# A change to a kernel

A Trainium2 kernel in Tile. Each change is traced through the code before it is run; then its result is given, and at the end why.

## The inputs

From the reference program:

~~~python
D_MODEL = 1024
BATCH = 1
SEQ = 512
DEPTH = 2
DA_HEADS = 4
DA_QK_DIM = 64
DA_V_DIM = 2 * DA_QK_DIM
DA_ROT_DIM = DA_QK_DIM // 4
ROPE_THETA = 500000.0
Q_BLOCK = 128
RET_HEADS = 4
RET_QK_DIM = 32
RET_V_DIM = 2 * RET_QK_DIM
RET_THETA = 10000.0
RET_CHUNK = 128
POOL_GROUPS = 4
POOL_DIM = 64
POOL_WINDOWS = (2, 4, 8, 16)
DA_WIDTH = DA_HEADS * DA_V_DIM
RET_WIDTH = RET_HEADS * RET_V_DIM
POOL_WIDTH = POOL_GROUPS * POOL_DIM
MIX_WIDTH = DA_WIDTH + RET_WIDTH + POOL_WIDTH
SPLIT_SIZES = (DA_HEADS * 2 * DA_QK_DIM, DA_HEADS * 2 * DA_QK_DIM, DA_WIDTH,
               RET_HEADS * RET_QK_DIM, RET_HEADS * RET_QK_DIM, RET_WIDTH, RET_WIDTH,
               POOL_WIDTH)
IN_WIDTH = 2560
D_FF = 2816
CONV_WIDTH = 3
EPS = 1e-6
N_META = 16
GRID_W = 64
GLA_HEADS = 4
GLA_DK = 64
GLA_DV = 128
GLA_KEY = GLA_HEADS * GLA_DK
GLA_VAL = GLA_HEADS * GLA_DV
GLA_RANK = 16
GLA_TAU = 16.0
CHUNK = 64
ATT_HEADS = 8
ATT_KV_HEADS = 2
HEAD_DIM = 64
ATT_Q = ATT_HEADS * HEAD_DIM
def setup_inputs(seed=0):
    out = dict(first_inputs(seed))
    for name, value in second_inputs(seed + 1).items():
        if name != "x":
            out[name + "_2"] = value
    return out
def setup_inputs(seed=0):
    import zlib
    import numpy as np
    out = dict(_drawn_inputs(seed))
    spreads = {}
    factors = {'meta_tokens_2': 3.312,
     'norm_gains_2': 4.562,
     'gla_b2_2': 5.688,
     'gla_gn_2': 8.0,
     'q_norm_2': 8.0,
     'k_norm_2': 8.0,
     'b_merge_2': 8.0,
     'final_norm_2': 2.731}
    for name, (base, spread) in spreads.items():
        noise = np.random.default_rng([zlib.crc32(name.encode()), seed]).standard_normal(out[name].shape)
        drawn = base * np.exp(spread * noise) if base else spread * noise
        out[name] = __import__('jax').numpy.asarray(drawn.astype(out[name].dtype))
    for name, factor in factors.items():
        out[name] = (out[name] * factor).astype(out[name].dtype)
    return out
~~~

## The kernel

This version passes the check below. Parts that the changes do not touch are left out, as marked.

~~~python
import math
from contextlib import ExitStack
import numpy as np
import concourse.bacc as bacc
import concourse.bass as bass
import concourse.tile as tile
from concourse import mybir
from concourse._compat import with_exitstack
from concourse.bass_utils import run_bass_kernel_spmd
F32 = mybir.dt.float32
F32R = mybir.dt.float32r
BF16 = mybir.dt.bfloat16
I32 = mybir.dt.int32
AF = mybir.ActivationFunctionType
ALU = mybir.AluOpType
AX = mybir.AxisListType
PSUM = bass.MemoryType.PSUM
D = 1024
NX = 512
NMETA = 16
T2 = NX + NMETA
NK = 8
DFF = 2816
NF = DFF // 128
L = 2
EPS = 1e-6
LAM_INIT = [0.8 - 0.6 * math.exp(-0.3 * l) for l in range(L)]
V1 = 213
V2 = 48
SW8 = [i + 8 if i < 8 else (i - 8 if i < 16 else i) for i in range(32)]
SW16 = [(i + 16) % 32 for i in range(32)]
NSLOT = 63
FA = (1.5, 0.8)
FQ = 4.0
LAG = 2
PO = ()
PR = 0
NR = 5
FRL = 1.5
FRN = 2.0
VG = 3
RG = 10
FG = (2.5, 1.0)
FR = 0.0
WB = {"raw": 3, "whi": 5, "wlo": 5}
ORD = "f A0 B0 C1 D1 f E2 F2 G3"
VQ = 1
UO = ((0, 1, 2, 3),) * 3 + ((3, 2, 1, 0),)
FD = (1.3, 1.3, 1.3, 1.3, 1.3, 1.3)
MID = 4
class Net:
    def __init__(self, ctx, tc, d):
        nc = self.nc = tc.nc
        self.tc = tc
        self.d = d
        self.n = 0
        self.xp = ctx.enter_context(tc.tile_pool(name="xp", bufs=1))
        self.cp = ctx.enter_context(tc.tile_pool(name="cp", bufs=1))
        self.sp = ctx.enter_context(tc.tile_pool(name="sp", bufs=NSLOT))
        self.mp = ctx.enter_context(tc.tile_pool(name="mp", bufs=24))
        self.qp = ctx.enter_context(tc.tile_pool(name="qp", bufs=8))
        self.wp = ctx.enter_context(tc.tile_pool(name="wp", bufs=4))
        self.pstack = ctx.enter_context(ExitStack())
        self.block = 0
        self.filler = iter(())
        self.got = {}
        self.cst = self.cp.tile([128, 144], F32, name="cst")
        self.v2 = self.cp.tile([128, 2 * V2 + 8], F32, name="v2")
        self.v1 = self.slot("v1")
        self.xt = [self.xp.tile([128, T2], F32, name=f"xt{k}") for k in range(NK)]
        nc.scalar.dma_start(self.v1[:, : 2 * V1], d["vec1"])
        nc.gpsimd.dma_start(self.cst, d["cst"])
        nc.scalar.dma_start(self.v2, d["vec2"])
        self.pre = []
        self.ident = self.cst[:, 0:128]
        self.c1024 = self.cst[:, 128:129]
        self.c128 = self.cst[:, 129:130]
        self.hm64 = self.cst[:, 130:132]
    def begin(self, srcs, T, g):
        nc = self.nc
        self.pre = [self.wload(s) for s in srcs]
        for k in range(NK):
            nc.sync.dma_start(self.xt[k][:, :NX], self.d["x"][k])
        for k in range(NK):
            nc.gpsimd.dma_start(self.xt[k][:, NX:T2], self.d["meta"][k])
        c = slice(0, T)
        xs = [self.xsplit(k, g(k), c) for k in range(NK)]
        for k in range(NK):
            self.sumsq(k, self.xt[k][:, c], c)
        return xs
    def nm(self, s):
        self.n += 1
        return f"{s}_{self.n}"
    def slot(self, name, dt=F32):
        return self.sp.tile([128, T2], dt, tag="s", name=self.nm(name))
    def small(self, name, dt=F32):
        return self.mp.tile([128, 32], dt, tag="m", name=self.nm(name))
    def sq128(self, name):
        return self.qp.tile([128, 128], F32, tag="q", name=self.nm(name))
    def psum(self, block):
        if block == self.block:
            return
        self.pstack.close()
        self.block = block
        mk = lambda n, b: self.pstack.enter_context(self.tc.tile_pool(name=n, bufs=b, space=PSUM))
        if block == 1:
            self.psF, self.psA = mk("psF", 2), mk("psA", 4)
        else:
            self.psP = mk("psP", 3)
        self.psS = mk(f"psS{block}", 2)
    def P(self, name):
        return self.psP.tile([128, 2, 512], F32, tag="P", name=self.nm(name))
    def S(self, name):
        return self.psS.tile([128, 512], F32, tag="S", name=self.nm(name))
    def F(self, name):
        return self.psF.tile([128, 512], F32, tag="F", name=self.nm(name))
    def A(self, name):
        return self.psA.tile([128, 512], F32, tag="A", name=self.nm(name))
    @staticmethod
    def flat(p):
        return p.rearrange("p a b -> p (a b)")[:, 256 : 256 + T2]
    def fill(self, us):
        while us > 0:
            c = next(self.filler, None)
            if c is None:
                return
            us -= c
    def need(self, *keys):
        for k in keys:
            while k not in self.got:
                if next(self.filler, None) is None and k not in self.got:
                    raise KeyError(k)
        r = [self.got.pop(k) for k in keys]
        return r if len(r) > 1 else r[0]
    def drain(self):
        for _ in self.filler:
            pass
    def wload(self, src):
        if self.pre:
            return self.pre.pop(0)
        nc = self.nc
        n = src.shape[-1]
        tile_ = lambda name, dt: self.wp.tile([128, 1024], dt, tag=name, name=self.nm(name), bufs=WB[name])
        raw = tile_("raw", F32)
        nc.sync.dma_start(raw[:, :n], src)
        hi, lo = tile_("whi", F32R), tile_("wlo", F32R)
        nc.scalar.activation(hi[:, :n], raw[:, :n], AF.Copy)
        nc.vector.tensor_tensor(out=lo[:, :n], in0=raw[:, :n], in1=hi[:, :n], op=ALU.subtract)
        return hi, lo
    def split(self, a, name):
        nc = self.nc
        T = a.shape[-1]
        h = self.slot(name + "h", F32R)
        l = self.slot(name + "l", F32R)
        nc.scalar.activation(h[:, :T], a, AF.Copy)
        nc.vector.tensor_tensor(out=l[:, :T], in0=a, in1=h[:, :T], op=ALU.subtract)
        return h, l
    def mm3(self, ps, w, wc, xs, T, first, last, M=128, halves=(0, 1)):
        nc = self.nc
        wh, wl = w
        xh, xl = xs
        whole = T == NX and len(halves) == 2
        for i, (a, b) in enumerate(((wh, xh), (wh, xl), (wl, xh))):
            st, sp = first and i == 0, last and i == 2
            lh = a[:, wc : wc + M]
            if whole:
                nc.tensor.matmul(ps[:M, :], lhsT=lh, rhs=b[:, :NX], start=st, stop=sp)
                continue
            for h in halves:
                c = slice(0, 256) if h == 0 else slice(256, T)
                if T == NX:
                    o = ps[:M, c]
                else:
                    o = ps[:M, 0, 256:512] if h == 0 else ps[:M, 1, 0 : T - 256]
                nc.tensor.matmul(o, lhsT=lh, rhs=b[:, c], start=st, stop=sp)
    def outs(self, n, T, name="g", tag=None):
        if self.block == 1:
            ps = [(tag or self.A)(name) for _ in range(n)]
            return [(p, p) for p in ps]
        ps = [self.P(name) for _ in range(n)]
        return [(p[:, 0, :], p[:, 0, :]) if T == NX else (p, self.flat(p)) for p in ps]
    def group(self, srcs, xs, T, ps, halves=((0, 1),), r=None):
        ws = [self.wload(c) for c in srcs]
        rb = None
        for hv in halves:
            for k in range(NK):
                for w, o in zip(ws, ps):
                    self.mm3(o[0], w, k * 128, xs[k], T, k == 0, k == NK - 1, halves=hv)
                if r is not None and hv is halves[-1] and k == MID:
                    rb = self.stats2(r, T)
        return rb
    def job(self, key, srcs, xs, T, evac, M=128):
        us = (6 * 0.113 if T == T2 else 3 * 0.216)
        res = []
        for i, src in enumerate(srcs):
            w = self.wload(src)
            p = self.outs(1, T, tag=self.block == 1 and self.F)[0]
            for k in range(NK):
                self.mm3(p[0], w, k * M, xs[k], T, k == 0, k == NK - 1, M)
                yield us
            res.append(evac(i, p[1]))
        self.got[key] = res[0] if len(res) == 1 else res
    def xsplit(self, k, g, c=slice(0, NX), dst=None):
        if g is None:
            return None
        nc = self.nc
        x = self.xt[k][:, c]
        h, l = dst or (self.slot("xh", F32R), self.slot("xl", F32R))
        nc.scalar.activation(h[:, c], x, AF.Copy, scale=g)
        nc.vector.scalar_tensor_tensor(out=l[:, c], in0=x, scalar=g, in1=h[:, c], op0=ALU.mult, op1=ALU.subtract)
        return h, l
    def sumsq(self, k, src, c):
        nc = self.nc
        if k == 0:
            if c.start == 0:
                self.acc = self.slot("acc")
            nc.scalar.activation(self.acc[:, c], src, AF.Square)
        else:
            sq = self.slot("sq")
            nc.scalar.activation(sq[:, c], src, AF.Square)
            nc.vector.tensor_tensor(out=self.acc[:, c], in0=self.acc[:, c], in1=sq[:, c], op=ALU.add)
    def finish(self, k, T, g):
        c = slice(0, T)
        r = self.xsplit(k, g, c)
        self.sumsq(k, self.xt[k][:, c], c)
        return r
    def compact(self, sq, blocks, col, ps, off=0, stride=1):
        nc = self.nc
        w = col.shape[-1]
        for b in blocks:
            n = 128 if b < 4 else NMETA
            c = off + b * stride
            nc.tensor.matmul(ps[:n, c : c + w], lhsT=sq[:, b * 128 : b * 128 + n], rhs=col, start=True, stop=True)
    def rsqrt(self, ps, blocks, w, f=None, scale=None):
        nc = self.nc
        meta = 4 in blocks
        a0, n = w * blocks[0], w * (blocks[-1] + 1)
        m0 = 4 * w
        t = self.small("rs_t")
        if meta:
            nc.gpsimd.memset(t[:, m0:n], 1.0)
        parts = [(128, blocks[0], min(blocks[-1] + 1, 4))] + ([(NMETA, 4, 5)] if meta else [])
        for p, b0, b1 in parts:
            o, i = t[:p, w * b0 : w * b1], ps[:p, w * b0 : w * b1]
            if f is not None:
                ft = f[:p, b0:b1].unsqueeze(2).to_broadcast([p, b1 - b0, w])
                o3, i3 = (v.rearrange("p (b w) -> p b w", w=w) for v in (o, i))
                nc.vector.tensor_tensor(out=o3, in0=i3, in1=ft, op=ALU.mult)
                i = o
            if scale is None:
                nc.vector.tensor_scalar(out=o, in0=i, scalar1=EPS, scalar2=None, op0=ALU.add)
            else:
                nc.vector.tensor_scalar(out=o, in0=i, scalar1=scale, scalar2=EPS, op0=ALU.mult, op1=ALU.add)
        ty = self.small("rs_y")
        t, y, a, b = t[:, a0:n], ty[:, a0:n], self.small("rs_a")[:, a0:n], self.small("rs_b")[:, a0:n]
        nc.vector.tensor_scalar(
            out=a.bitcast(I32), in0=t.bitcast(I32), scalar1=1, scalar2=None, op0=ALU.logical_shift_right
        )
# ... lines 259 to 269 left out
    def bcast(self, r, blocks, o, heads=1, stride=None, off=0, base=0):
        nc = self.nc
        stride = stride or heads
        m = 128 // heads
        for b in blocks:
            n = 128 if b < 4 else NMETA
            c = off + b * stride
            t0 = 128 * b - base
            for h in range(heads):
                nc.tensor.matmul(
                    o[m * h : m * h + m, t0 : t0 + n], lhsT=r[:n, c + h : c + h + 1].to_broadcast([n, m]),
                    rhs=self.ident[:n, :n], start=True, stop=True,
                )
    def bc_ps(self, T):
        return self.S("bc") if T == NX else self.flat(self.P("bc"))
    def stats(self, T):
        ps = self.S("ssq")
        bl = range(4 if T == NX else 5)
        self.compact(self.acc, bl, self.c1024, ps)
        return self.rsqrt(ps, bl, 1)
    def stats2(self, r, T):
        rb = self.slot("rbc")
        for bl in (range(4),) if T == NX else (range(4), (4,)):
            bc = self.S("bc")
            t0 = 128 * bl[0]
            n = min(T - t0, NX)
            self.bcast(r, bl, bc, base=t0)
            self.nc.scalar.copy(rb[:, t0 : t0 + n], bc[:, :n])
        return rb
    def mul_r(self, ps, rb, name):
        T = ps.shape[-1]
        t = self.slot(name)
        self.nc.vector.tensor_tensor(out=t[:, :T], in0=ps, in1=rb[:, :T], op=ALU.mult)
        return t
    def rope(self, t, C, Sn, mask, T, name, pool=None):
        nc = self.nc
        s = self.slot(name + "s")
        nc.vector.stream_shuffle(out=s[:, :T], in_=t[:, :T], mask=mask)
        o = self.slot(name)
        (pool or nc.vector).tensor_tensor(out=o[:, :T], in0=t[:, :T], in1=C[:, :T], op=ALU.mult)
        nc.vector.tensor_tensor(out=s[:, :T], in0=s[:, :T], in1=Sn[:, :T], op=ALU.mult)
        nc.vector.tensor_tensor(out=o[:, :T], in0=o[:, :T], in1=s[:, :T], op=ALU.add)
        return o
    def load(self, name, src, n):
        t = self.slot(name)
        self.nc.gpsimd.dma_start(t[: src.shape[0], :n], src)
        return t
    def c1(self, l, off):
        return lambda k: self.v1[:, l * V1 + off + k : l * V1 + off + k + 1]
    def evac_y(self, m, ps, c, gcol, y=None):
        nc = self.nc
        y = y or self.slot("y")
        self.sumsq(m, ps, c)
        nc.scalar.activation(y[:, c], ps, AF.Copy, scale=gcol(m))
        return y
    def out1(self, srcs, ks, ins, ys, gcol, next_g, tn):
# ... lines 326 to 329 left out
        H = (slice(0, 256), slice(256, NX))
# ... lines 331 to 362 left out
    def mixer1(self, l, xs):
        nc, d = self.nc, self.d
        wi = d["w_in"]
        T = NX
        B4 = range(4)
        V = slice(0, NX)
# ... lines 369 to 384 left out
        else:
            rb = self.group([wi[l, 0], wi[l, 1], wi[l, 4]], xs, T, ps[:3], halves=((0,), (1,)), r=r)
        r8 = self.small("r8")
        nc.vector.tensor_scalar(out=r8[:, 0:4], in0=r[:, 0:4], scalar1=0.125, scalar2=None, op0=ALU.mult)
        nc.vector.tensor_scalar(out=r8[:, 4:8], in0=r[:, 0:4], scalar1=-0.125, scalar2=None, op0=ALU.mult)
# ... lines 390 to 392 left out
        def job_vr():
            wv = [self.wload(d["w_vr"][l, c]) for c in range(2)]
            vr = [self.slot("vr") for _ in range(2)]
            for b in B4:
# ... lines 397 to 409 left out
                for j in range(2 * (b % 2)):
                    c = slice(256 * j, 256 * j + 256)
                    nc.scalar.activation(vr[b // 2][:, c], pv[:, c], AF.Copy, scale=r[:, b - 1 + j : b + j])
            self.got["vr"] = vr
        def job_u1():
            w = self.wload(wi[l, 5])
            p = self.A("u1")
            for k in range(NK):
                self.mm3(p, w, k * 128, xs[k], T, k == 0, k == NK - 1)
                yield 0.65
            self.got["u1"] = p
        def evac_g(i, p):
            g = self.mul_r(p, rb, "gr")
            nc.scalar.activation(g[:, V], g[:, V], AF.Silu)
            return g
        def job_vda():
# ... lines 426 to 439 left out
            for b in B4:
                nc.scalar.activation(vda[b][:, V], pv[b], AF.Copy, scale=r[:, b : b + 1])
            self.got["vda"] = vda
        PE_ = lambda m: nc.gpsimd if m in PO else nc.vector
# ... lines 444 to 464 left out
        def jobs():
            yield from job_u1()
            yield from job_vr()
            for h in range(5):
                if h == VG:
                    yield from self.job("g", [wi[l, 2], wi[l, 3]], xs, T, evac_g)
                if h == VQ:
                    yield from job_vda()
                if h == 4:
                    break
                yield from self.job(("qk", h), [wi[l, 6 + 2 * h], wi[l, 7 + 2 * h]], xs, T, evac_qk)
        self.filler = jobs()
        def pool_half(i, p):
# ... lines 478 to 492 left out
            for hf in range(2):
# ... lines 494 to 498 left out
                )
                tmp = self.small("pt")
                nc.vector.tensor_tensor(out=tmp[a, :16], in0=s[a, 16:32], in1=rec[a, c0 : c0 + 16], op=ALU.mult)
                nc.vector.tensor_tensor(out=pl[a, :16], in0=tmp[a, :16], in1=u[a, 16:32], op=ALU.subtract)
            return pl
        def pool_out(i, pl):
            py = self.S("py")
            nc.tensor.matmul(py, lhsT=pw[:, 128 * i : 128 * i + 128], rhs=pl[:, V], start=True, stop=True)
            yp = self.slot("yp")
            nc.scalar.activation(yp[:, V], py, AF.Copy, scale=self.c1(l, 35)(i))
            return self.split(yp[:, V], "op")
        qr = self.rope(self.mul_r(ps[0][1], rb, "qr"), crt, srt, SW16, T, "qrr")
# ... lines 511 to 513 left out
        vr = self.need("vr")
        self.fill(FR)
        po = [self.A("or") for _ in range(2)]
        osl = []
# ... lines 518 to 532 left out
        for i in range(2):
            for j in range(4):
                n = NX - 128 * j
                ph = []
                for hh in range(2):
# ... lines 538 to 545 left out
                    ph.append(p)
                self.fill(FRL)
                if pend:
                    ret_pv(*pend.pop())
                pend.append((i, j, ph))
            if i == 0:
                o_pool.append(pool_out(0, pl0))
                pl1 = pool_half(1, u1)
        self.fill(FRL)
        ret_pv(*pend.pop())
        o_pool.append(pool_out(1, pl1))
        def ret_norm(i):
# ... lines 558 to 562 left out
            nc.scalar.activation(sq[:, V], os[:, V], AF.Square)
            self.fill(FRN)
            va = self.S("va")
            self.compact(sq, B4, self.hm64, va, 0, 2)
            rv = self.rsqrt(va, B4, 2)
            self.fill(FRN)
            bc = self.S("bcr")
            self.bcast(rv, B4, bc, heads=2)
# ... lines 571 to 575 left out
        def ret_gate():
            gs = self.need("g")
            for i, os in enumerate(o_ret):
                nc.vector.tensor_tensor(out=os[:, V], in0=os[:, V], in1=gs[i][:, V], op=ALU.mult)
                o_ret[i] = mixl[4 + i] = self.split(os[:, V], "ore")
        mbf = self.cp.tile([128, 128], BF16, name=self.nm("mbf"), tag="mbf")
        ibf = self.cp.tile([128, 128], BF16, name=self.nm("ibf"), tag="ibf")
        nc.vector.tensor_copy(mbf, msk[:, :128])
        nc.vector.tensor_copy(ibf, self.ident)
        ls = self.small("ls")
        for i in range(2):
            pr = self.slot("lp")
# ... lines 588 to 590 left out
            nc.vector.reduce_sum(out=ls[:, i : i + 1], in_=pr[:, :64], axis=AX.X)
        nc.scalar.activation(ls[:, :2], ls[:, :2], AF.Exp)
        nlam = self.small("nlam")
        nc.vector.tensor_tensor(out=nlam[:, :1], in0=ls[:, 1:2], in1=ls[:, 0:1], op=ALU.subtract)
        nc.vector.tensor_scalar(
# ... lines 596 to 606 left out
        def s1(h, i):
            if i == UO[h][0]:
                qk[h] = self.need(("qk", h))
                dr[h] = self.small("dr")
            qh, kh = qk[h]
            n = 128 * (i + 1)
            qb = slice(n - 128, n)
            st = self.small("dst")
            scs = []
            for m in range(2):
# ... lines 617 to 624 left out
        def sB(h, i, st, scs):
# ... lines 626 to 630 left out
            for m in range(2):
                nc.scalar.activation(
                    p[m][:, :n], scs[m][:, :n], AF.Exp, scale=r8[:, i : i + 1], bias=st[:, 2 + m : 3 + m],
                    accum_out=st[:, 4 + m : 5 + m],
                )
# ... lines 636 to 644 left out
        def s2(h, i, p):
            n = 128 * (i + 1)
            tr = self.S("dtr")
            for j in range(i + 1):
                nc.tensor.transpose(tr[:, 128 * j : 128 * j + 128], p[:, 128 * j : 128 * j + 128], self.ident)
            return tr
        def sD(h, i, tr):
            n = 128 * (i + 1)
            at = self.slot("dat")
            nc.scalar.copy(at[:, :n], tr[:, :n])
            return at
        od = {}
        def s3(h, i, at):
            if i == UO[h][0]:
                od[h] = self.S("od"), self.small("dss")
            o, ss = od[h]
            c = slice(128 * i, 128 * i + 128)
            for j in range(i + 1):
                nc.tensor.matmul(
                    o[:, c], lhsT=at[:, 128 * j : 128 * j + 128], rhs=vda[j][:, 128 * h : 128 * h + 128],
                    start=j == 0, stop=j == i,
                )
        def s4(h, i):
# ... lines 668 to 673 left out
            for _ in range(2):
                nc.vector.tensor_tensor(out=ss[:, 0:4], in0=ss[:, 0:4], in1=r1, op=ALU.mult)
            rv = self.rsqrt(ss, B4, 1, scale=1.0 / 128)
            nc.vector.tensor_tensor(out=rv[:, 0:4], in0=rv[:, 0:4], in1=r1, op=ALU.mult)
            os = self.slot("dos")
# ... lines 679 to 683 left out
        def fin2(os):
            tr = self.S("dto")
            for b in B4:
                c = slice(128 * b, 128 * b + 128)
                nc.tensor.transpose(tr[:, c], os[:, c], self.ident)
            h, l = self.slot("odh", F32R), self.slot("odl", F32R)
            g = nlam[:, 1:2]
            nc.scalar.activation(h[:, V], tr, AF.Copy, scale=g)
            nc.vector.scalar_tensor_tensor(
                out=l[:, V], in0=tr, scalar=g, in1=h[:, V], op0=ALU.mult, op1=ALU.subtract
            )
            o_da.append((h, l))
        mixl = {6: o_pool[0], 7: o_pool[1]}
        wouts = {}
        def wo_group(ms, tag):
            p = self.outs(len(ms), T, "wo", tag)
            w = [self.wload(d["w_out"][l, m]) for m in ms]
            wouts[ms] = (p, w)
            for n, k in enumerate(worder[:7]):
                while len(o_da) <= k if k < 4 else k not in mixl:
                    yield 1e9
                src = o_da[k] if k < 4 else mixl[k]
                for j in range(len(ms)):
                    self.mm3(p[j][0], w[j], 128 * k, src, T, n == 0, False)
                    yield 0.65
        def tail_jobs(t):
            yield from t
            yield from wo_group((0, 1), self.F)
        self.filler = tail_jobs(self.filler)
        q4 = []
        N = 16
# ... lines 715 to 736 left out
        for n in range(N + 5):
            if n == RG:
                ret_gate()
            for o in ORD.split():
                if o == "f":
                    self.fill(FD[n // 4])
                else:
                    step(o[0], n - int(o[1]))
        while q4:
            fin2(q4.pop(0)[1])
        self.fill(1e8)
        for _ in wo_group((2, 3), self.A):
            pass
# ... lines 750 to 766 left out
    def mlp1(self, l, xs, next_g, tn):
        nc, d = self.nc, self.d
        V = slice(0, NX)
# ... lines 770 to 773 left out
        def conv(m):
            cs = []
            for c, u in zip((m, m + NF), pend[m]):
                o = self.slot("cc")
                nc.scalar.activation(o[:, V], u[:, 16:T2], AF.Identity, scale=w2(c), bias=cb(c))
                for s, w in ((15, w1), (14, w0)):
                    nc.vector.scalar_tensor_tensor(
# ... lines 781 to 825 left out
    def down(self, srcs, acts, T, p):
        for c in range(3):
            w = self.wload(srcs[c])
            for k in range(8 * c, min(8 * c + 8, NF)):
                self.mm3(p[0], w, 128 * (k % 8), acts[k], T, k == 0, k == NF - 1)
    def c2(self, l, off):
        return lambda k: self.v2[:, l * V2 + off + k : l * V2 + off + k + 1]
    def ffn2(self, l, f, xs, next_g, out=None):
        nc, d = self.nc, self.d
        T = NX if (l, f) == (L - 1, 1) else T2
# ... lines 836 to 902 left out
    def finals(self, out, rb, c):
        nc = self.nc
        for k in range(NK):
            y = self.slot("fy")
            nc.vector.scalar_tensor_tensor(
                out=y[:, c], in0=self.xt[k][:, c], scalar=self.v2[:, 2 * V2 + k : 2 * V2 + k + 1],
                in1=rb[:, c], op0=ALU.mult, op1=ALU.mult,
            )
            (nc.sync if k % 2 else nc.scalar).dma_start(out[k][:, c], y[:, c])
    def mixer2(self, l, xs, next_g):
        nc, d = self.nc, self.d
        last = l == L - 1
        T = T2
        TO = NX if last else T2
        B5 = range(5)
        BO = range(4 if last else 5)
        self.psum(2)
        w2 = d["w_in2"]
        PERM = lambda b: (128, b * 128) if b < 4 else (NMETA, NX)
        ropc = self.load("ropc", d["rope_ax"][0], T)
        rops = self.load("rops", d["rope_ax"][1], T)
        ps = self.outs(2, T)
        r = self.stats(T)
        rb = self.group([w2[l, 0], w2[l, 1]], xs, T, ps, r=r)
        r2 = self.small("r2")
        nc.gpsimd.memset(r2[:, 4:5], 1.0)
        nc.vector.tensor_tensor(out=r2[:, 0:4], in0=r[:, 0:4], in1=r[:, 0:4], op=ALU.mult)
        nc.vector.tensor_tensor(out=r2[:NMETA, 4:5], in0=r[:NMETA, 4:5], in1=r[:NMETA, 4:5], op=ALU.mult)
        qc, qs = self.slot("qc"), self.slot("qs")
        vc = self.c2(l, 28)
        nc.vector.tensor_scalar_mul(qc, ropc, vc(0))
        nc.vector.tensor_scalar_mul(qs, rops, vc(1))
        nc.vector.tensor_scalar_mul(ropc, ropc, vc(2))
        nc.vector.tensor_scalar_mul(rops, rops, vc(3))
        def to_tok(t, blocks):
            p = self.P("tt")
            for b in blocks:
                n, t0 = PERM(b)
                o = p[:, 0, t0 : t0 + 128] if b < 4 else p[:n, 1, :128]
                nc.tensor.transpose(o, t[:, t0 : t0 + n], self.ident)
            return p
        va = [self.slot("va") for _ in range(4)]
        vam = self.slot("vam")
        def evac_t(name):
            return lambda i, p: self.mul_r(p, rb, name)
        def evac_raw(i, p):
            t = self.slot("qx")
            nc.scalar.copy(t, p)
            return t
        def evac_lr(i, p):
            lr = self.slot("lr")
            nc.vector.tensor_tensor(out=lr[:32], in0=p[:32], in1=rb[:32], op=ALU.mult)
            nc.gpsimd.memset(lr[32:33, :], 1.0)
            return lr
        def put_v(h, t):
            p = to_tok(t, B5)
            for b in range(4):
                nc.scalar.copy(va[b][:, 128 * h : 128 * h + 128], p[:, 0, 128 * b : 128 * b + 128])
            nc.scalar.copy(vam[:NMETA, 128 * h : 128 * h + 128], p[:NMETA, 1, :128])
        def gate(i, m):
            g = self.need(("g", i, m))
            nc.scalar.activation(g[:, :TO], g[:, :TO], AF.Sigmoid, bias=self.c2(l, 32 + 8 * i)(m))
            return g
        def jobs():
            for j in range(1, 4):
                yield from self.job(("q", j), [w2[l, 2 + j]], xs, T, evac_raw)
            yield from self.job("lr", [d["w_lr"][l]], xs, T, evac_lr, M=32)
            for i in range(2):
                yield from self.job(("qa", i), [w2[l, 6 + i]], xs, T, evac_t("qa"))
                yield from self.job(("ka", i), [w2[l, 8 + i]], xs, T, evac_t("ka"))
            pend = None
            for h in range(4):
                yield from self.job("tva", [w2[l, 10 + h]], xs, T, evac_t("tva"))
                if pend:
                    put_v(*pend)
                    yield 0.6
                pend = (h, self.got.pop("tva"))
            yield from self.job(("r", 0), [w2[l, 14]], xs, TO, evac_t("ra"))
            put_v(*pend)
            self.got["v"] = True
            for h in range(1, 4):
                yield from self.job(("r", h), [w2[l, 14 + h]], xs, TO, evac_t("ra"))
            for i in (1, 0):
                for m in range(NK):
                    yield from self.job(("g", i, m), [w2[l, 18 + 8 * i + m]], xs, TO, evac_t("gg"))
            for m in range(NK):
                p = self.outs(1, TO, "pb")[0]
                w = self.wload(d["w_pab"][l, m][:, 512:])
                for k in range(4):
                    self.mm3(p[0], w, 128 * k, o_b[k], TO, k == 0, k == 3)
                    yield 0.68
                g = gate(1, m)
                nc.vector.tensor_tensor(out=g[:, :TO], in0=p[1], in1=g[:, :TO], op=ALU.mult)
                self.got[("pb", m)] = g
        self.filler = jobs()
        def qk_norm(t, name):
            sq = self.slot("qsq")
            nc.scalar.activation(sq, t, AF.Square)
            vs = self.S("qva")
            self.compact(sq, B5, self.hm64, vs, 0, 2)
            rv = self.rsqrt(vs, B5, 2, r2)
            for p, b0, b1 in ((128, 0, 4), (NMETA, 4, 5)):
                o = rv[:p, 2 * b0 : 2 * b1].rearrange("p (b w) -> p b w", w=2)
                nc.vector.tensor_tensor(
                    out=o, in0=o, in1=r[:p, b0:b1].unsqueeze(2).to_broadcast([p, b1 - b0, 2]), op=ALU.mult
                )
            return rv
        def q_ready(j, t):
            rv = qk_norm(t, "q")
            sc = self.small("qsc")
            nc.vector.tensor_scalar(out=sc[:, 0:8], in0=rv[:, 0:8], scalar1=0.125, scalar2=None, op0=ALU.mult)
            nc.vector.tensor_scalar(out=sc[:, 8:16], in0=rv[:, 0:8], scalar1=-0.125, scalar2=None, op0=ALU.mult)
            q = self.rope(t, qc, qs, SW16, T, "qxr")
            if not last:
                bc = self.S("bcm")
                self.bcast(rv, (4,), bc, heads=2, base=NX)
                nc.vector.tensor_tensor(out=mq32[:, 16 * j : 16 * j + 16], in0=q[:, NX:T2], in1=bc[:, :NMETA], op=ALU.mult)
            return q, sc
        tv = self.mul_r(ps[1][1], rb, "tv")
        k_raw = self.slot("kraw")
        nc.scalar.copy(k_raw, ps[0][1])
        t = self.filler
        self.filler = self.job(("q", 0), [w2[l, 2]], xs, T, evac_raw)
        rk = qk_norm(k_raw, "k")
        self.fill(3.0)
        bc = self.bc_ps(T)
        self.bcast(rk, B5, bc, heads=2)
        nc.vector.tensor_tensor(out=k_raw, in0=k_raw, in1=bc, op=ALU.mult)
        kx = self.rope(k_raw, ropc, rops, SW16, T, "kxr")
        self.drain()
        self.filler = t
        mq32 = None if last else self.sq128("mq32")
        qx = {0: q_ready(0, self.need(("q", 0)))}
        p = to_tok(tv, B5)
        vb, vbm = self.slot("vb"), self.sq128("vbm")
        nc.scalar.copy(vb[:, :NX], p[:, 0, :])
        nc.scalar.copy(vbm[:NMETA, :], p[:NMETA, 1, :128])
        self.fill(FQ)
        kst = []
        for hf in range(2):
            a, o = slice(64 * hf, 64 * hf + 64), slice(64 - 64 * hf, 128 - 64 * hf)
            kh, kl = self.slot("kh", F32R), self.slot("kl", F32R)
            nc.scalar.activation(kh[a], kx[a], AF.Copy)
            nc.vector.tensor_tensor(out=kl[a], in0=kx[a], in1=kh[a], op=ALU.subtract)
            nc.scalar.activation(kh[o], kx[a], AF.Copy)
            nc.scalar.activation(kl[o], kl[a], AF.Copy)
            kst.append((kh, kl))
        zero = self.sq128("zero")
        nc.gpsimd.memset(zero, 0.0)
        def q_stack(q):
            res = []
            for hf in range(2):
                a, o = slice(64 * hf, 64 * hf + 64), slice(64 - 64 * hf, 128 - 64 * hf)
                s = self.slot("qst", F32R)
                nc.scalar.activation(s[a], q[a], AF.Copy)
                nc.vector.tensor_tensor(out=s[o], in0=q[a], in1=s[a], op=ALU.subtract)
                res.append(s)
            return res
        def s1(sc, terms):
            for jj, kc in ((0, slice(0, 256)), (1, slice(256, T2))):
                o = sc[:, 0, 256:512] if jj == 0 else sc[:, 1, 0 : T2 - 256]
                ops = [(q, kk) for q, hf in terms for kk in kst[hf]]
                for i, (q, kk) in enumerate(ops):
                    nc.tensor.matmul(o, lhsT=q, rhs=kk[:, kc], start=i == 0, stop=i == len(ops) - 1)
        def softmax(sc, scale, nscale):
            st = self.small("st")
            f = self.flat(sc)
            nc.vector.reduce_max(out=st[:, 0:1], in_=f, axis=AX.X)
            nc.vector.tensor_scalar(out=st[:, 1:2], in0=st[:, 0:1], scalar1=nscale, scalar2=None, op0=ALU.mult)
            p = self.slot("pp")
            nc.scalar.activation(p, f, AF.Exp, scale=scale, bias=st[:, 1:2], accum_out=st[:, 2:3])
            nc.vector.reciprocal(out=st[:, 3:4], in_=st[:, 2:3])
            nc.vector.tensor_scalar_mul(p, p, st[:, 3:4])
            return sc, p
        def s2(sc, p):
            tr = self.S("ptr")
            for b in range(4):
                nc.tensor.transpose(tr[:, 128 * b : 128 * b + 128], p[:, 128 * b : 128 * b + 128], self.ident)
            trm = sc[:NMETA, 1, 384:512]
            nc.tensor.transpose(trm, p[:, NX:T2], self.ident)
            pt, ptm = self.slot("pt"), self.sq128("ptm")
            nc.scalar.copy(pt[:, :NX], tr)
            nc.scalar.copy(ptm[:NMETA, :], trm)
            return pt, ptm
        def s3(o, ptp, n=128):
            for b in range(5):
                for hf in range(2):
                    a = slice(64 * hf, 64 * hf + 64)
                    pt, ptm = ptp[hf]
                    c = slice(0, 128) if n == 128 else a
                    lh = vb[:, 128 * b + 64 * hf : 128 * b + 64 * hf + 64] if b < 4 else vbm[:NMETA, a]
                    rh = pt[:, 128 * b + c.start : 128 * b + c.stop] if b < 4 else ptm[:NMETA, c]
                    nc.tensor.matmul(o[a], lhsT=lh, rhs=rh, start=b == 0, stop=b == 4)
        o_b = []
        def evac_o(j, o):
            h, lo = self.slot("obh", F32R), self.slot("obl", F32R)
            nc.scalar.activation(h[:, :NX], o, AF.Copy)
            nc.vector.tensor_tensor(out=lo[:, :NX], in0=o, in1=h[:, :NX], op=ALU.subtract)
            o_b.append((h, lo))
        units = [(j, i, hf) for j in range(4) for i in range(4) for hf in range(2)]
        if not last:
            units.append("meta")
        N = len(units)
        scs, pts = {}, {}
        o_ps = None
        for n in range(N + 4):
            if n < N:
                u = units[n]
                if u == "meta":
                    ops = []
                    for hf in range(2):
                        a, o = slice(64 * hf, 64 * hf + 64), slice(64 - 64 * hf, 128 - 64 * hf)
                        t = self.slot("mq", F32R)
                        nc.vector.tensor_copy(t[:, :128], zero)
                        nc.scalar.activation(t[a, a], mq32[a, :64], AF.Copy)
                        nc.vector.tensor_tensor(out=t[o, a], in0=mq32[a, :64], in1=t[a, a], op=ALU.subtract)
                        ops.append((t[:, :128], hf))
                    scl = 0.125, -0.125
                else:
                    j, i, hf = u
                    if i == 0 and hf == 0:
                        st2 = q_stack(qx[j][0])
                    ops = [(st2[hf][:, 128 * i : 128 * i + 128], hf)]
                    c = 2 * i + hf
                    scl = qx[j][1][:, c : c + 1], qx[j][1][:, 8 + c : 9 + c]
                sc = self.P("sc")
                s1(sc, ops)
                scs[n] = softmax(sc, *scl)
                if u != "meta" and u[1:] == (1, 1) and j < 3:
                    qx[j + 1] = q_ready(j + 1, self.need(("q", j + 1)))
            if 0 <= n - 1 < N:
                pts[n - 1] = s2(*scs.pop(n - 1))
            self.fill(FA[0])
            m = n - 2
            if 0 <= m < N:
                u = units[m]
                if u == "meta":
                    om = self.S("om")
                    pt = pts.pop(m)
                    s3(om[:, :64], (pt, pt), 64)
                elif u[2] == 1:
                    j, i, _ = u
                    if i == 0:
                        o_ps = self.S("oa")
                    s3(o_ps[:, 128 * i : 128 * i + 128], (pts.pop(m - 1), pts.pop(m)))
                    if i == 3:
                        evac_o(j, o_ps)
            self.fill(FA[1])
        if not last:
            for j in range(4):
                h, lo = o_b[j]
                om_j = om[:, 16 * j : 16 * j + 16]
                nc.scalar.activation(h[:, NX:T2], om_j, AF.Copy)
                nc.vector.tensor_tensor(out=lo[:, NX:T2], in0=om_j, in1=h[:, NX:T2], op=ALU.subtract)
        cm = self.load("cm", d["gla_cm"], 288)
        w2b = self.load("w2b", d["gla_w2b"][l], 512)
        gmsk = self.slot("gmsk", I32)
        nc.gpsimd.dma_start(gmsk[:, :256], d["gla_mask"])
        lr = self.need("lr")
        gt, ab = [], []
        for b in B5:
            n, t0 = PERM(b)
            pg = self.S("pg")
            nc.tensor.matmul(pg[:n], lhsT=lr[:33, t0 : t0 + n], rhs=w2b[:33, :512], start=True, stop=True)
            g, e = self.slot("gt"), self.slot("ge")
            nc.scalar.activation(e[:n, :512], pg[:n], AF.Abs)
            nc.vector.tensor_tensor(out=g[:n, :512], in0=pg[:n], in1=e[:n, :512], op=ALU.subtract)
            gt.append(g)
            ab.append(e)
            self.fill(0.7)
        for b in B5:
            n, _ = PERM(b)
            nc.scalar.activation(ab[b][:n, :512], ab[b][:n, :512], AF.Exp, scale=-1.0)
        for b in B5:
            n, _ = PERM(b)
            nc.scalar.activation(ab[b][:n, :512], ab[b][:n, :512], AF.Ln, bias=1.0)
            nc.vector.scalar_tensor_tensor(
                out=gt[b][:n, :512], in0=gt[b][:n, :512], scalar=0.5, in1=ab[b][:n, :512], op0=ALU.mult, op1=ALU.subtract
            )
        self.fill(8.0)
        qa = [self.need(("qa", i)) for i in range(2)]
        ka = [self.need(("ka", i)) for i in range(2)]
        self.need("v")
        def v_of(b, h):
            return va[b][:, 128 * h : 128 * h + 128] if b < 4 else vam[:NMETA, 128 * h : 128 * h + 128]
        qd, kd, sm = {}, {}, {}
        seqs = [[4, 0, 1, 2, 3], [3, 2, 1, 0] if last else [3, 2, 1, 0, 4]]
        def g1(f, dr):
            ap = self.P("ga")
            af = ap.rearrange("p a b -> p (a b)")
            fc = slice(dr * 256 + f * 128, dr * 256 + f * 128 + 128)
            for b in B5:
                n, t0 = PERM(b)
                cmx = cm[:, 128 * dr : 128 * dr + 128] if b < 4 else cm[:NMETA, 256 + 16 * dr : 272 + 16 * dr]
                nc.tensor.matmul(af[:, t0 : t0 + n], lhsT=gt[b][:n, fc], rhs=cmx, start=True, stop=True)
            em = self.small("em")
            blocks = lambda t, o: t[:, :NX].rearrange("p (b t) -> p b t", b=4)[:, :, o : o + 1].rearrange("p b t -> p (b t)")
            mid, mid4 = 63 + dr, NX + 7 + dr
            nc.scalar.activation(em[:, 0:4], blocks(af, mid), AF.Exp)
            nc.scalar.activation(em[:, 4:5], af[:, mid4 : mid4 + 1], AF.Exp)
            E, Ei = self.slot("E"), self.slot("Ei")
            for e, s in ((Ei, -1.0), (E, 1.0)):
                nc.scalar.activation(e, af[:, :T2], AF.Exp, scale=s)
                nc.vector.memset(blocks(e, mid), 1.0)
                nc.vector.memset(e[:, mid4 : mid4 + 1], 1.0)
            nc.vector.tensor_tensor(out=Ei, in0=ka[f], in1=Ei, op=ALU.mult)
            e0 = 0 if dr else 127
            nc.vector.tensor_copy(em[:, 8:12], blocks(E, e0))
            em0 = NX if dr else T2 - 1
            nc.vector.tensor_copy(em[:, 12:13], E[:, em0 : em0 + 1])
            nc.vector.scalar_tensor_tensor(out=E, in0=qa[f], scalar=0.125, in1=E, op0=ALU.mult, op1=ALU.mult)
            qd[f, dr], kd[f, dr] = E, Ei
            return f, dr, em
        def g2(f, dr, em):
            bl = sorted(seqs[dr][:-1])
            p = to_tok(kd[f, dr], bl)
            tk, tkm = self.slot("kt"), None
            full = [b for b in bl if b < 4]
            c = slice(128 * full[0], 128 * full[-1] + 128)
            nc.scalar.copy(tk[:, c], p[:, 0, c])
            if 4 in bl:
                tkm = self.sq128("ktm")
                nc.scalar.copy(tkm[:NMETA, :], p[:NMETA, 1, :128])
            return f, dr, em, bl, tk, tkm
        def g3(f, dr, em, bl, tk, tkm):
            kv = self.P("kv")
            for b in bl:
                n = PERM(b)[0]
                for hh in range(2):
                    a = slice(64 * hh, 64 * hh + 64)
                    lh = tk[:, 128 * b + 64 * hh : 128 * b + 64 * hh + 64] if b < 4 else tkm[:NMETA, a]
                    o = kv[a, 0, 128 * b : 128 * b + 128] if b < 4 else kv[a, 1, :128]
                    nc.tensor.matmul(o, lhsT=lh, rhs=v_of(b, 2 * f + hh), start=True, stop=True)
            smt = self.slot("sm")
            smm = self.sq128("smm") if 4 in seqs[dr][1:] else None
            prev = None
            for c, nx in zip(seqs[dr], seqs[dr][1:]):
                kvb = kv[:, 0, 128 * c : 128 * c + 128] if c < 4 else kv[:, 1, :128]
                dst = smt[:, 128 * nx : 128 * nx + 128] if nx < 4 else smm
                if prev is not None:
                    nc.vector.tensor_tensor(out=dst, in0=prev, in1=kvb, op=ALU.add)
                    kvb = dst
                nc.vector.tensor_scalar(
                    out=dst, in0=kvb, scalar1=em[:, 8 + c : 9 + c], scalar2=em[:, nx : nx + 1],
                    op0=ALU.mult, op1=ALU.mult,
                )
                prev = dst
                sm[f, dr, nx] = dst
        combos = [(f, dr) for f in range(2) for dr in range(2)]
        a1, a2 = [], []
        for n in range(6):
            if n < 4:
                a1.append(g1(*combos[n]))
            self.fill(1.5)
            if 0 <= n - 1 < 4:
                a2.append(g2(*a1[n - 1]))
            self.fill(1.0)
            if 0 <= n - 2 < 4:
                g3(*a2[n - 2])
            self.fill(1.0)
        att = {}
        for b in BO:
            n, t0 = PERM(b)
            sc = self.P("gsc")
            for dr in range(2):
                for h in range(4):
                    f, hh = h // 2, h % 2
                    a = slice(64 * hh, 64 * hh + 64)
# ... lines 1271 to 1276 left out
            for dr in range(2):
                A = self.slot("A")
# ... lines 1279 to 1286 left out
            att[b] = A
            self.fill(1.0)
        gos, o_a = {}, []
        def g4(h):
            f, a = h // 2, slice(64 * (h % 2), 64 * (h % 2) + 64)
            op = self.P("go")
            o = lambda b: op[:, 0, 128 * b : 128 * b + 128] if b < 4 else op[:NMETA, 1, :128]
            ss = self.small("gss")
            for b in BO:
                n, t0 = PERM(b)
# ... lines 1297 to 1303 left out
            for b in BO:
                n = PERM(b)[0]
                nc.scalar.activation(self.sq128("gsq")[:n], o(b), AF.Square, accum_out=ss[:n, b : b + 1])
            rv = self.rsqrt(ss, BO, 1, scale=1.0 / 128)
            s = self.slot("gos")
            nc.vector.tensor_tensor(
# ... lines 1310 to 1331 left out
        for h in range(5):
            if h < 4:
                gos[h] = g4(h)
            self.fill(FG[0])
            if h:
                g5(h - 1, *gos.pop(h - 1))
            self.fill(FG[1])
        ys = []
        for m in range(NK):
# ... lines 1341 to 1363 left out
    def final(self, out):
        self.finals(out, self.stats2(self.stats(NX), NX), slice(0, NX))
ALL = ("m1", 0), ("f1", 0), ("m1", 1), ("f1", 1), ("f2", 0, 0), ("m2", 0), ("f2", 0, 1), ("f2", 1, 0), ("m2", 1), ("f2", 1, 1), ("end",)
# ... lines 1367 to 1407 left out
def fcol(v):
    return np.ascontiguousarray(np.asarray(v).reshape(-1, 128).T)
def chunks(w):
    *b, K, M = w.shape
    nb = len(b)
    w = w.reshape(*b, K // 128, 128, M // 128, 128)
    w = w.transpose(*range(nb), nb + 2, nb + 1, nb, nb + 3)
    return np.ascontiguousarray(w.reshape(*b, M // 128, 128, K))
def constants():
# ... lines 1417 to 1429 left out
    def table(rot, width, theta, reps):
        inv = f(theta) ** (-np.arange(0, rot, 2, dtype=f) / f(rot))
        ang = (pos[:, None] * inv[None, :].astype(f)).astype(f)
        cs, sn = np.cos(ang).astype(f).T, np.sin(ang).astype(f).T
        h = rot // 2
        C = np.ones((width, NX), f)
        S = np.zeros((width, NX), f)
        C[:h], C[h:rot] = cs, cs
        S[:h], S[h:rot] = -sn, sn
        return np.stack([np.tile(C, (reps, 1)), np.tile(S, (reps, 1))])
    c["rope_da"] = table(16, 64, 500000.0, 2)
    c["rope_ret"] = table(32, 32, 10000.0, 4)
    log_g = np.log(1.0 - 2.0 ** (-5.0 - np.arange(4)))
    dif = np.arange(NX)[None, :] - np.arange(128)[:, None]
# ... lines 1444 to 1457 left out
    colp = np.tile(np.arange(64), NX // 64).astype(f)
    C = np.ones((64, T2), f)
    S = np.zeros((64, T2), f)
# ... lines 1461 to 1465 left out
    c["rope_ax"] = np.stack([np.tile(C, (2, 1)), np.tile(S, (2, 1))])
# ... lines 1467 to 1551 left out
def kernel(**inputs):
    arrays = layout(inputs)
    nc = bacc.Bacc("TRN2", target_bir_lowering=False, num_devices=1)
    d = {
        n: nc.dram_tensor(n, v.shape, mybir.dt.from_np(v.dtype), kind="ExternalInput").ap()
        for n, v in arrays.items()
    }
    out = nc.dram_tensor("out", (NK, 128, NX), F32, kind="ExternalOutput").ap()
# ... lines 1560 to 1566 left out
~~~

## The check

Each version is built for the chip and then run in the instruction-level simulator with its race detector on. The run must end, and the outputs must be finite and agree with the reference within bounds. A version can fail by a data race, a semaphore race, a deadlock, NaN or inf, wrong values, a read of memory that it has not written, or a refusal by the build. The simulator fills memory that was never written with NaN and refuses most reads of bytes that still belong to an earlier tile. Tile gives a tile its slot at its first write; tiles of one tag take their slots in the order in which the code first writes them, while other ready work may be reordered; a deadlock over slots is found when the kernel is built.

## Change 1, to the kernel above

~~~diff
--- before.py
+++ after.py
@@ -30,8 +30,8 @@
 SW8 = [i + 8 if i < 8 else (i - 8 if i < 16 else i) for i in range(32)]
 SW16 = [(i + 16) % 32 for i in range(32)]
 NSLOT = 63
-FA = (1.5, 0.8)
-FQ = 4.0
+FA = (2.7,.1),(2.7,.1)
+FQ = 4.0, 4.0
 LAG = 2
 PO = ()
 PR = 0
@@ -135,6 +135,8 @@
     def drain(self):
         for _ in self.filler:
             pass
+    def table(self, f, r):
+        self.nc.scalar.activation(self.small("tab")[:1, :1], r[:1, :1], f, scale=0.0)
     def wload(self, src):
         if self.pre:
             return self.pre.pop(0)
@@ -1024,6 +1026,7 @@
         t = self.filler
         self.filler = self.job(("q", 0), [w2[l, 2]], xs, T, evac_raw)
         rk = qk_norm(k_raw, "k")
+        self.table(AF.Exp, rk)
         self.fill(3.0)
         bc = self.bc_ps(T)
         self.bcast(rk, B5, bc, heads=2)
@@ -1037,7 +1040,7 @@
         vb, vbm = self.slot("vb"), self.sq128("vbm")
         nc.scalar.copy(vb[:, :NX], p[:, 0, :])
         nc.scalar.copy(vbm[:NMETA, :], p[:NMETA, 1, :128])
-        self.fill(FQ)
+        self.fill(FQ[l])
         kst = []
         for hf in range(2):
             a, o = slice(64 * hf, 64 * hf + 64), slice(64 - 64 * hf, 128 - 64 * hf)
@@ -1132,7 +1135,7 @@
                     qx[j + 1] = q_ready(j + 1, self.need(("q", j + 1)))
             if 0 <= n - 1 < N:
                 pts[n - 1] = s2(*scs.pop(n - 1))
-            self.fill(FA[0])
+            self.fill(FA[l][0])
             m = n - 2
             if 0 <= m < N:
                 u = units[m]
@@ -1147,7 +1150,7 @@
                     s3(o_ps[:, 128 * i : 128 * i + 128], (pts.pop(m - 1), pts.pop(m)))
                     if i == 3:
                         evac_o(j, o_ps)
-            self.fill(FA[1])
+            self.fill(FA[l][1])
         if not last:
             for j in range(4):
                 h, lo = o_b[j]
~~~

### Trace

1. The hunks, in order.
- Constants: `FA` becomes one pair per layer, (2.7, 0.1) in place of (1.5, 0.8). `FQ` becomes (4.0, 4.0).
- New method `table`: one ScalarE activation into a new `small("tab")` tile (pool `mp`, tag "m", 24 slots), reading `r[:1, :1]` with `scale=0.0`.
- `self.table(AF.Exp, rk)` in `mixer2`, after `qk_norm(k_raw, "k")`.
- `fill(FQ[l])`, `fill(FA[l][0])`, `fill(FA[l][1])`: these set how much of `jobs()` is traced inside the attention loop. They touch psP (tag "P", 3 slots), tag "s" (63 slots), the weight tags raw/whi/wlo and the list `o_b`.

2. Indices. `l` is 0 or 1, and both tuples have two entries. `FQ[l]` is 4.0 as before, so that hunk traces the same code.

3. The `table` instruction. `rk` is the tile returned by `rsqrt`, and `qk_norm` slices it as `rv[:p, 2*b0:2*b1]`. Partition 0, column 0 lies in the part (128, 0, 4), which `qk_norm` rewrites in place just before the call, so the byte is written under that name. Both operands are fp32 in SBUF on partition 0, which is legal for ScalarE. The value is exp(0·x) = 1 for finite x, and `rk` is finite because EPS is added before the root. Its ScalarE neighbours in the code are the `Square` in `qk_norm` and the `AF.Copy` in `wload`, and neither shares bytes with "tab". Nothing reads "tab", so its slot is free after its one write. The next "m" tiles, in `q_ready`, find room: the live ones are `r`, `r2`, `rk` and the rsqrt temporaries, far fewer than 24. The tail of `rsqrt` is left out.

4. Filler pace, old against new. A job yields `us` = 0.678 eight times for T2, and 0.648 when TO = NX. `fill` pulls until the budget is at or below 0.
- Old, 0.678: 1.5 takes 3 pulls (2.034), 0.8 takes 2 (1.356), so 5 per trip.
- New, 0.678: 2.7 takes 4 pulls (3 give 2.034, 4 give 2.712), 0.1 takes 1, so 5 per trip. Only the split moves, from 3+2 to 4+1.
- Old, 0.648: 1.5 takes 3 (1.944), 0.8 takes 2, so 5.
- New, 0.648: 4 pulls give 2.592 < 2.7, so 5 pulls plus 1, which is 6 per trip. This holds only for l = 1.

5. How far does the filler run? The list of pulls is: q1–q3 24, lr 8 (32), qa/ka 32 (64), tva 32 plus three yields of 0.6 (99), r0–r3 32 (131), gates 128 (259), then the pb jobs. `fill(4.0)` takes 6 pulls first.
- l = 0: N + 4 = 37 trips give 6 + 185 = 191, plus a few extra pulls where a 0.6 yield falls (2.034 + 0.6 = 2.634 < 2.7 adds one).
- `need(("q", j+1))` falls at n = 3, 11, 19. At n = 3, 6 + 15 = 21 pulls are done and q1 needs 9. At n = 11 and n = 19, q2 and q3 are long finished, so no extra pull is forced.
- l = 1: N = 32, 36 trips. Pull 99 is reached near trip 18 (6 + 5·18 = 96, plus up to 3). The remaining 18 trips at 6 give about 99 + 108 = 207, against about 186 before.
- Question: does the pb job read `o_b[k]` before `evac_o` appends it? It starts at pull 260, and 207 < 260. All four `o_b` entries exist by then, and the meta columns for l = 0 are written right after the loop.

6. Pressure on tag "s". Each finished job leaves one live "s" tile until it is consumed late.
- l = 0: about 191–194 pulls, 60–63 into the gates, so 7 finished, against the old 60 to 62, also 7. The eighth evacuation needs pull 131 + 65 = 196 and is not reached.
- l = 1: old 186 − 131 = 55 pulls, 6 gates finished. New about 76, 9 gates finished, three more live tiles at the loop's end.
- Count at the end of the loop for l = 1: v1 1, xs 16, rb 1, lr 1, qa/ka 4, va and vam 5, r 4, gates 9, vb 1, o_b 8, kst 4, `qst` 2, pp/pt about 4. The sum is 60, under 63. `qc`, `qs` are free after n = 19. Most of the gates arrive while `o_b` is still at 3 entries (6 tiles).
- After the loop, kst, qst, pp, pt and vb (11) leave, giving 49. Then cm, w2b, gmsk add 3, gt and ab add 10, lr leaves: 61. `fill(0.7)` five times takes 10 pulls, one more gate: 62. `ab` (5) and `w2b` are released by reads traced before `fill(8.0)`, which adds 13 pulls and two gates: about 58.
- The g loop adds E/Ei 8, kt, sm up to 4 and five more gates (6 trips × 7 pulls), while qa/ka and gt (9) leave by the last `g1`. At n = 3: 58 + 8 + 2 sm + 1 kt + 3 gates = 72 by this count, less qa0/ka0 = 70.

7. That figure exceeds 63, and the passing code would count 67 in the same way, so step 6 overcounts. `xs` stays needed until the gate jobs end, so it remains. The error must be in items whose lifetimes are set by lines left out or in the pull counts, and the total cannot be formed exactly. What stands is the difference: for l = 1 about three more gate tiles are live through the GLA phase than in the passing code. Layer 0 of the passing code runs 191 pulls against 186 and its later fills take similar counts, so it covers only one of those three.

8. Recount of the base. Tile gives a slot at first write and frees it after the last reader. `ropc`, `rops`, `acc` are already out. Step 6 took o_b as 8, r 4, va 5, xs 16, v1, rb, cm, gmsk 4, gt 5, qa/ka 4: 46 before gates. Gates at `fill(8.0)` end: new (76 + 23)/8 = 12, total 58; old 9, total 55. At `g1` n = 3, old: 55 + 8 − 2 + 3 + 2 or 3 = 66. The passing code still exceeds 63 on paper, which shows the scheduler delays gate evacuations: a "gg" write may wait, but later first writes of tag "s" (E, Ei) queue behind it in code order. Relief comes only from releases of gt, qa, ka, kt, which need those later E writes. The passing code therefore sits at or very near the limit.

9. PSUM. psP holds the job tile, `sc` n and `sc` n−1; `s2` frees the latter before `fill`. A job boundary inside either fill needs at most the old job's slot, freed by its evacuation. Three slots suffice under either split.

10. Weighing. `table` and the PSUM order close cleanly, and values do not depend on pace. The one open risk is tag "s": three more long-lived gate tiles in layer 1 in a phase where the count is at the limit of 63, consumed only after GLA. The count is not exact, but the margin appears smaller than three, so the forecast is a slot deadlock found at build.

Verdict before the run: it deadlocks (chance of passing: 42 in 100).

### Result

The version deadlocked.

~~~text
DeadlockException: Deadlock detected!
Tile gg_4333_30028 (needed by I-30029, InstTensorTensor from kernel.py::304) is waiting for a slot of tag 's' of pool 'sp' (bufs=63); all of that tag's slots are held by E_4315_29911, E_4319_29953, E_4331_30013, Ei_4316_29912, Ei_4320_29954, Ei_4332_30014, cm_4280_29755, gg_4191_29275, gg_4204_29344, gg_4215_29399, gg_4233_29487, gg_4244_29552, gg_4255_29607, gg_4263_29660, gg_4270_29707, gg_4275_29740, gg_4295_29803, gg_4303_29857, gg_4308_29890, gg_4321_29965, gmsk_4282_29759, gt_4284_29763, gt_4287_29775, gt_4290_29787, gt_4293_29799, gt_4301_29820, ka_4041_28405, kt_4327_29988, obh_4013_28 [cut]
Tile kv_4340_30055 (needed by I-30056, InstMatmult from kernel.py::1238) is waiting for a slot of tag 'P' of pool 'psP' (bufs=3); all of that tag's slots are held by g_4325_29973, g_4337_30036, tt_4338_30043.
Tile whi_4390_30333 (needed by I-30335, InstActivation from kernel.py::149) is waiting for a slot of tag 'whi' of pool 'wp' (bufs=5); all of that tag's slots are held by whi_4348_30109, whi_4361_30171, whi_4367_30209, whi_4371_30230, whi_4380_30280.
Tile raw_4426_30484 (needed by I-30485, InstDMACopy from kernel.py::147) is waiting for a slot of tag 'raw' of pool 'wp' (bufs=3); all of that tag's slots are held by raw_4389_30331, raw_4407_30405, raw_4411_30426.
If the tiles on a line above must be live at the same time, raise bufs= for their tag or give some of them another tag.
  line 1563, in kernel: with tile.TileContext(nc) as tc:
~~~

## Trying a fix

Steps 4 and 10 found it: `gg_4333_30028` waits for tag "s" (`bufs=63`, holder list cut). Nine listed `gg` holders, 4191 to 4275, precede `cm_4280_29755`, matching step 6's layer 1 count. The layer 1 pair must return to five pulls of 0.648, split four and one.

~~~diff
--- before.py
+++ after.py
@@ -31,5 +31,5 @@
 SW16 = [(i + 16) % 32 for i in range(32)]
 NSLOT = 63
-FA = (2.7,.1),(2.7,.1)
+FA = (2.7,.1),(2.5,.1)
 FQ = 4.0, 4.0
 LAG = 2
~~~

At 0.648, three pulls give 1.944 and four give 2.592, so 2.5 takes four and 0.1 one. At 0.678, even with one 0.6 yield (2.634), it also takes four. Layer 1 thus ends each trip at the passing version's pull count, 186 after 36 trips, without three extra gates. The remaining risk is the fourth pull placed before `s3` and `evac_o`, which may shift a slot within a trip. Layer 0 is unchanged, and the message names only later tiles. Chance of passing: 88 in 100.

The patched version passed the check.

The pass confirms that restoring five pulls per layer 1 trip suffices; the patched version was not run on a chip. The patch cures the fault for the check and adds no ordering. It gives up the sixth pull in each 0.648 trip, while `table`, layer 0's 2.7 and a four-plus-one split stay. The run does not test the hunks apart or show how many "s" slots remain free.

## Why change 1 failed

By the checker's rule, tiles of one tag are first written in code order, so a later "s" tile whose use would free slots cannot go ahead of a waiting gate tile. A gate tile stays live through the GLA loop: the pb jobs take only those of `i` = 1 and write back into the same tile, and no printed line reads those of `i` = 0. At the jam `gg_4333_30028` has no "s" slot, and two gate job tiles and `tt_4338_30043`, whose own copy into a later `kt` queues behind it, fill psP. So `kv_4340_30055` cannot be written and `kt_4327_29988` is not released. Before the change, 3 + 2 pulls per trip kept enough of those results out of the GLA phase.

On a chip. The build stops while the instructions are being ordered, so no program exists and nothing reaches a chip.

The trace in hindsight. Steps 4 and 7 decided it: 6 pulls per trip at 0.648 leave more `gg` tiles live through GLA. Step 6, "old 186 − 131 = 55 pulls, 6 gates finished", is right for the old pace. Step 8, "Relief comes only from releases of gt, qa, ka, kt", leaves out `cm`, whose last printed read is also in the fourth `g1`; `xs` stays needed until the last gate job. Its continuation, "which need those later E writes", is false for `gt` and `kt`: they are released by the matmuls into `ga` and `kv`, which need "P" slots.

The slot totals in steps 6 to 8 (70 for the new code, 67 and 66 for the passing code) exceeded 63 and were never resolved, so the margin was a guess. They overcount: they keep the five `gt` tiles past the matmuls of the fourth `g1`, and they include `v1`, which no printed line of `mixer2` reads. Without `v1` the count at the jam comes to 63: E/Ei 6, gg 13, gt 5, o_b 8, xs 16, va and vam 5, ra 4, and one each of cm, gmsk, rb, qa, ka and kt. The inference of step 8, "which shows the scheduler delays gate evacuations", therefore has no support. Step 7 is wrong to place the error only in left-out lines or in the pull counts: the printed `g1` shows that the `gt` tiles leave before the fourth `E` is written.

The "five more gates" of step 6 are four, because 12 of the 16 are finished before the g loop. Step 9 cleared psP for the attention loop only; the message shows psP full in the GLA loop. The patched version passes with `table` kept, which supports step 3, and with the four-plus-one split in both layers, so the split alone was not the fault.

To carry over. When `fill` budgets change, recount pulls per trip for each yield size, then count the extra job results that stay live in the shared tag at its fullest later phase, together with the PSUM tiles their evacuations hold.
